# A change to a kernel

A Trainium2 kernel in Tile for eight cores. Each change is traced through the code before it is run; then its result is given, and at the end why.

## The inputs

From the reference program:

~~~python
D_MODEL = 1024
BATCH = 1
SEQ = 512
DEPTH = 2
N_MIXERS = 2
N_A = (DEPTH + 1) // 2
N_B = DEPTH // 2
HG_HEAD_DIM = 128
HG_HEADS = D_MODEL // HG_HEAD_DIM
HG_DIM = HG_HEADS * HG_HEAD_DIM
HG_CHUNK = 64
D_INNER = 2 * D_MODEL
SSM_HEAD_DIM = 64
SSM_HEADS = D_INNER // SSM_HEAD_DIM
SSM_GROUPS = 8
SSM_HPG = SSM_HEADS // SSM_GROUPS
SSM_STATE = 128
SSM_CONV = 5
SSD_CHUNK = 128
GN = SSM_GROUPS * SSM_STATE
CONV_DIM = D_INNER + 2 * GN
B_PROJ = 2 * D_INNER + 2 * GN + 2 * SSM_HEADS
D_FF = ((8 * D_MODEL // 3 + 255) // 256) * 256
FFN_CONV = 3
EPS = 1e-6
kernel_name = "hgrn2_mamba2_convglu_bidir_hybrid"
_first_inputs = setup_float32
_narrow_inputs = setup_float32
~~~

The reference program's inputs, by name, type and shape, before any split over the cores:

~~~text
x: bfloat16 [1, 512, 1024]
norm1_w: bfloat16 [2, 1024]
norm2_w: bfloat16 [2, 1024]
a_w_in: bfloat16 [1, 1024, 5120]
a_lb_logits: bfloat16 [3, 1024]
a_norm_w: bfloat16 [1, 128]
a_w_out: bfloat16 [1, 1024, 1024]
b_w_in: bfloat16 [1, 1024, 6208]
b_conv_w: bfloat16 [1, 5, 4096]
b_conv_b: bfloat16 [1, 4096]
b_dt_bias: bfloat16 [1, 2, 32]
b_a_log: bfloat16 [1, 2, 32]
b_d_skip: bfloat16 [1, 32]
b_norm_w: bfloat16 [1, 2048]
b_w_out: bfloat16 [1, 2048, 1024]
ffn_w_in: bfloat16 [2, 1024, 5632]
ffn_conv_w: bfloat16 [2, 3, 2816]
ffn_conv_b: bfloat16 [2, 2816]
ffn_w_out: bfloat16 [2, 2816, 1024]
final_norm_w: bfloat16 [1024]
~~~

## The kernel

This version passes the check below. Parts that the changes do not touch are left out, as marked.

~~~python
import numpy as np
import ml_dtypes
from concourse import mybir
import concourse.bass as bass
BF = mybir.dt.bfloat16
F32 = mybir.dt.float32
U16 = mybir.dt.uint16
ACT = mybir.ActivationFunctionType
ALU = mybir.AluOpType
G8 = [list(range(8))]
EIGHT = ("core_a", "core_b", "hbm")
EPS = 1e-6
T = 512
TL = 64
KD = 8
def input_shard_spec():
    return {
        "x": (None, EIGHT, None),
        "ffn_conv_w": (None, None, EIGHT),
        "ffn_conv_b": (None, EIGHT),
        "b_norm_w": (None, EIGHT),
    }
def _const_mats():
    p = np.arange(128)[:, None]
    t = np.arange(128)[None, :]
    mats = []
    for d in range(2):
        for h in (64, 32, 16):
            o = t // (2 * h) * (2 * h)
            second = (t - o) >= h
            if d == 0:
                m = np.where(second, (p >= o + h) & (p <= t), (p > t) & (p <= o + h - 1))
            else:
                m = np.where(second, (p >= o + h) & (p < t), (p >= t) & (p <= o + h - 1))
            mats.append(m.astype(np.float32))
        o = t // 16 * 16
        if d == 0:
            b = ((p >= o) & (p <= t)).astype(np.float32) - ((p >= o) & (p <= o + 7))
        else:
            b = ((p >= t) & (p <= o + 15)).astype(np.float32) - ((p >= o + 8) & (p <= o + 15))
        mats += [b, -b]
        if d == 0:
            mats += [(p <= t).astype(np.float32), (p > t).astype(np.float32)]
        else:
            mats += [(p >= t).astype(np.float32), (p < t).astype(np.float32)]
    mats.append((p == t).astype(np.float32))
    c = np.stack(mats, axis=1).astype(ml_dtypes.bfloat16)
    same = (p // 16) == (t // 16)
    mk = np.stack([same & (p <= t), same & (p >= t)], axis=1).astype(np.uint16)
    return np.ascontiguousarray(c), np.ascontiguousarray(mk)
def kernel(tc, ins, outs):
    nc = tc.nc
    V, S, PE, GP, SY = nc.vector, nc.scalar, nc.tensor, nc.gpsimd, nc.sync
    cm, mk = _const_mats()
    cm_d = nc.inline_tensor(cm, name="constmats")
    mk_d = nc.inline_tensor(mk, name="masks16")
    SYNC = mybir.DependencyInfo(mybir.DependencyClass.Sync, mybir.DependencyReason.DATA)
    ENG = mybir.EngineType
    def gate(dma, inst):
        if inst is not None:
            tc.add_manual_dep(dma.ins, inst.ins.name, SYNC, reason="dma window")
        return dma
    def table(name):
        S.preload_act_table_set(name)
    LNEXP, EXPTANH, SILU = "natural_log_exp_and_others", "exp_and_others", "silu_and_others"
    with tc.sbuf_pool(name="sb", bufs=1) as sb, tc.sbuf_pool(name="wk", bufs=2) as wk, \
         tc.psum_pool(name="ps", bufs=8) as ps, \
         tc.manual_schedule(engines={ENG.PE, ENG.Activation, ENG.DVE, ENG.Pool, ENG.SP}):
        def bank(dtype=F32, cols=512, parts=128):
            return ps.tile([parts, cols], dtype, name="bank", tag="bank")
        def rot(shape, dtype, tag):
            small = shape[-1] < 256 and len(shape) == 2
            t = ("sm", 3) if small else (("tf", 7) if dtype == F32 else ("tb", 6))
            return wk.tile(shape, dtype, name=tag, tag=t[0], bufs=t[1])
        xs = sb.tile([64, 1024], BF, name="xs", tag="xs")
        SY.dma_start(out=xs[:], in_=ins["x"][0])
        table(LNEXP)
        pid = SY.partition_id()
        st0 = sb.tile([16, 128], BF, name="st0")
        st1 = sb.tile([32, 128], BF, name="st1")
        st2 = sb.tile([8, 352], BF, name="st2")
        st3 = sb.tile([6, 512], BF, name="st3")
        cmat = sb.tile([128, 15, 128], BF, name="cmat")
        masks = sb.tile([128, 2, 128], U16, name="masks")
        S.dma_start(out=cmat[:, 14], in_=cm_d[:, 14])
        S.dma_start(out=st0[:], in_=ins["norm1_w"].rearrange("l (k p) -> (l k) p", p=128))
        wAo = sb.tile([128, KD, 1024], BF, name="wAo", tag="tBo")
        ident = cmat[:, 14]
        wA = sb.tile([128, KD, 5, 128], BF, name="wA", tag="t12")
        def load_wA(s, after, k0=0, k1=8):
            gate(SY.dma_start(out=wA[:, k0:k1, s], in_=ins["a_w_in"][0, k0 * 128:k1 * 128, bass.ds(pid * 128 + s * 1024, 128)].rearrange("(k p) n -> p k n", p=128)), after)
        load_wA(1, None)
        load_wA(2, None, 0, 6)
        SY.dma_start(out=st1[26:29], in_=ins["a_lb_logits"][:, bass.ds(pid * 128, 128)])
        SY.dma_start(out=st1[0:16], in_=ins["norm2_w"].rearrange("l (k p) -> (l k) p", p=128))
        SY.dma_start(out=st1[16:24], in_=ins["final_norm_w"].rearrange("(k p) -> k p", p=128))
        SY.dma_start(out=st1[24:26], in_=ins["b_norm_w"].rearrange("o (k p) -> (o k) p", p=128))
        SY.dma_start(out=st1[29:30], in_=ins["a_norm_w"][:, :])
        ones = sb.tile([128, 128], BF, name="ones")
        V.memset(ones[:], 1.0)
        zeros = sb.tile([128, 128], BF, name="zeros")
        V.memset(zeros[:], 0.0)
        epsc = sb.tile([128, 1], F32, name="epsc")
        V.memset(epsc[:], EPS)
        cols = sb.tile([128, 64], F32, name="cols")
        hT = sb.tile([128, KD, TL], F32, name="hT")
        uT = sb.tile([128, KD, T], BF, name="uT")
        rsA = sb.tile([128, 8, TL], F32, name="rsA")
        ush = sb.tile([128, KD, TL], BF, name="ush")
        sq = sb.tile([128, KD, TL], BF, name="sq")
        V.memset(sq[:], 0.0)
        wz = sq[:].rearrange("p k t -> p (k t)")
        uTr = uT[:].rearrange("p k (r t) -> p k r t", r=8)
        rsF = rsA[:].rearrange("p r t -> p (r t)")
        def fill(n):
            p = bank()
            for _ in range(n):
                PE.matmul(p[:], lhsT=ones[:], rhs=cmat[:, 0:4].rearrange("p a b -> p (a b)"), start=True, stop=True)
        def make_hw(eng, wofs, a, b):
            eng.tensor_tensor(hw[:, a:b], hT[:, a:b], cols[:, wofs + a:wofs + b].unsqueeze(2).to_broadcast([128, b - a, TL]), ALU.mult)
        def weighted(p, k, i, wofs):
            V.scalar_tensor_tensor(out=ush[:, k], in0=p[:, i * TL:(i + 1) * TL], scalar=cols[:, wofs + k:wofs + k + 1], in1=hw[:, k], op0=ALU.mult, op1=ALU.add)
        def send_h(wofs, piece, pre):
            with tc.collective(replica_groups=G8, shared_outs=[uT[:], rsA[:]], sems=5) as cc:
                ssp = bank()
                def stat(q):
                    for k in (2 * q, 2 * q + 1):
                        PE.matmul(ssp[:, :TL], lhsT=ones[:], rhs=sq[:, k], start=(k == 0), stop=(k == KD - 1))
                for q in range(4):
                    sl = slice(2 * q, 2 * q + 2)
                    p = piece(q)
                    if wofs != 24:
                        for i in range(2):
                            weighted(p, 2 * q + i, i, wofs)
                    src = resid(p, q)
                    if wofs == 24:
                        V.tensor_tensor(ush[:, sl], src, cols[:, wofs + 2 * q:wofs + 2 * q + 2].unsqueeze(2).to_broadcast([128, 2, TL]), ALU.mult)
                    lastsq = S.activation(sq[:, sl], src, ACT.Square)
                    inc = 0
                    for k in (2 * q, 2 * q + 1):
                        inc += cc.remote_dma_broadcast_einops(uTr[:, k], ush[:, k], remote_sem=cc.sems[q], repeat="R p t -> S p R t")
                    cc.wait_inc(cc.sems[q], inc, acquire=[uT[:, sl]])
                    if q > 1:
                        stat(q - 2)
                pre()
                stat(2)
                stat(3)
                lnv = rot([128, TL], F32, "lnv")
                S.activation(lnv[:], ssp[:, :TL], ACT.Ln, scale=1.0 / 1024, bias=epsc[:])
                rstd = rot([128, TL], F32, "rstd")
                last = S.activation(rstd[:], lnv[:], ACT.Exp, scale=-0.5)
                inc = cc.remote_dma_broadcast_einops(rsA[:], rstd[:], remote_sem=cc.sems[4], repeat="R p t -> S p R t")
                cc.wait_inc(cc.sems[4], inc, acquire=[rsA[:]])
            return last, lastsq
        def rs_tok(pool):
            r = pool.tile([128, 2, 4], F32, name="rsT")
            dg = rot([128, T], F32, "dg")
            dgv = dg[:].rearrange("p (z t) -> p z t", z=4)
            V.tensor_tensor(dgv, rsF.rearrange("p (z t) -> p z t", z=4), ident.unsqueeze(1).to_broadcast([128, 4, 128]), ALU.mult)
            V.tensor_reduce(out=r[:, 0], in_=dgv, axis=mybir.AxisListType.X, op=ALU.add)
            V.tensor_scalar(out=r[:, 1], in0=r[:, 0], scalar1=0.5, scalar2=None, op0=ALU.mult)
            return r
        def in_proj(p, w, ks, n=128):
            for k in ks:
                mm = PE.matmul(p[0:n], lhsT=w(k), rhs=uT[:, k], start=(k == 0), stop=(k == KD - 1))
            return mm
        def out_mm(p, lhs_of, rhs_list, d, mid=None):
            n = len(rhs_list)
            d_ = d % (p.shape[-1] // TL)
            o = p[:, d_ * TL:(d_ + 1) * TL]
            for i, (np_, r) in enumerate(rhs_list):
                if mid and i == n - 8:
                    mid()
                mm = PE.matmul(o, lhsT=lhs_of(i, np_, d), rhs=r, start=(i == 0), stop=(i == n - 1))
            return mm
        def resid(p, q):
            sl = slice(2 * q, 2 * q + 2)
            V.tensor_tensor(hT[:, sl], p[:, 0:128].rearrange("p (k t) -> p k t", k=2), hT[:, sl], ALU.add)
            return hT[:, sl]
        def resid_part(p, q0):
            h = hT[:, q0:q0 + 4].rearrange("p k t -> p (k t)")
            return V.tensor_tensor(h, p[:, 0:256], h, ALU.add)
        wFo = sb.tile([128, 8, 3, 1024], BF, name="wFo")
        wF = {}
        def load_wF(l, after, between=lambda: None):
            wF[l] = sb.tile([128, KD, 704], BF, name="wF%d" % l, tag="wF")
            for s in range(2):
                for hh in range(2):
                    gate(SY.dma_start(out=wF[l][:, hh * 4:hh * 4 + 4, s * 352:(s + 1) * 352],
                                      in_=ins["ffn_w_in"][l, hh * 512:(hh + 1) * 512, bass.ds(pid * 352 + s * 2816, 352)].rearrange("(k p) n -> p k n", p=128)), after)
                    between()
        def load_wAo(after, between):
            for a, b in ((0, 2), (2, 4), (4, 6), (6, 8)):
                gate(SY.dma_start(out=wAo[:, a:b], in_=ins["a_w_out"][0, a * 128:b * 128].rearrange("(k p) n -> p k n", p=128)), after)
                between()
        def load_wFo(l, j, after, hhs=range(4)):
            n = 128 if j < 2 else 96
            src = ins["ffn_w_out"][l].rearrange("(r c) n -> c r n", r=8)[j * 128:j * 128 + n]
            for hh in hhs:
                gate(SY.dma_start(out=wFo[0:n, 2 * hh:2 * hh + 2, j], in_=src[:, 2 * hh:2 * hh + 2]), after)
        def load_wFo1(l, j, r, after):
            src = ins["ffn_w_out"][l].rearrange("(r c) n -> c r n", r=8)[j * 128:j * 128 + 128]
            gate(SY.dma_start(out=wFo[:, r, j], in_=src[:, r]), after)
        def load_wFo2(l, half, after, rs_=(0, 4)):
            src = ins["ffn_w_out"][l].rearrange("(r c) n -> c r n", r=8)[256:352]
            cs = slice(512 * half, 512 * half + 512)
            for r in rs_:
                gate(SY.dma_start(out=wFo[0:96, r:r + 4, 2, cs], in_=src[:, r:r + 4, cs]), after)
        wl = {}
        def load_wB(part, after, k0=0, k1=8):
            if part == 0:
                wl["B"] = sb.tile([128, KD, 768], BF, name="wB", tag="t12")
            wB = wl["B"]
            bw = ins["b_w_in"][0]
            for (dst, n, off, mul, a) in ((512, 128, 4096, 128, 0), (640, 128, 5120, 128, 1), (256, 256, 2048, 256, 2), (0, 256, 0, 256, 2)):
                if a == part:
                    gate(SY.dma_start(out=wB[:, k0:k1, dst:dst + n], in_=bw[k0 * 128:k1 * 128, bass.ds(pid * mul + off, n)].rearrange("(k p) n -> p k n", p=128)), after)
        def load_wBo(after):
            wBo = wl["Bo"] = sb.tile([128, 8, 2, 1024], BF, name="wBo", tag="tBo")
            src = ins["b_w_out"][0].rearrange("(r j p) n -> p r j n", r=8, j=2)
            for r in range(8):
                gate(SY.dma_start(out=wBo[:, r], in_=src[:, r]), after)
        warm = bank()
        for _ in range(7):
            PE.matmul(warm[:], lhsT=zeros[:], rhs=wz, start=True, stop=True)
        cp = tc.sbuf_pool(name="la", bufs=1, reuse_waits="tile")
        cur = cp.__enter__()
        xsn = cur.tile([64, 2, 1024], BF, name="xsn", tag="t80")
        xsq, xn = xsn[:, 0], xsn[:, 1]
        x1 = sb.tile([64, 4], F32, name="x1")
        S.activation(xsq[:, 0:512], xs[:, 0:512], ACT.Square, scale=1.0 / 32, accum_out=x1[:, 1:2])
        V.tensor_tensor_reduce(out=xsq[:, 512:1024], in0=xs[:, 512:1024], in1=xs[:, 512:1024], scale=1.0 / 1024, scalar=EPS, op0=ALU.mult, op1=ALU.add, accum_out=x1[:, 2:3])
        S.activation(x1[:, 3:4], x1[:, 1:2], ACT.Ln, bias=x1[:, 2:3])
        S.activation(x1[:, 0:1], x1[:, 3:4], ACT.Exp, scale=-0.5)
        colp = bank(BF, 64)
        PE.transpose(colp[:, 0:16], st0[:], ident[0:16, 0:16])
        PE.matmul(warm[:, 0:360], lhsT=zeros[:], rhs=wz[:, 0:360], start=True, stop=True)
        KL, ABT = [], []
        for d in range(2):
            kl = cur.tile([128, 3, T], BF, name="Kl%d" % d, tag="s4%d" % d)
            GP.memset(kl[:, 2], 0.0)
            ab = cur.tile([128, 4, 128], BF, name="attB%d" % d)
            GP.memset(ab[:], 0.0)
            KL.append(kl)
            ABT.append(ab)
        with tc.collective(replica_groups=G8, shared_outs=[uT[:]], sems=4) as cc:
            def norm_x(a, b):
                V.tensor_scalar(out=xn[:, a:b], in0=xs[:, a:b], scalar1=x1[:, 0:1], scalar2=None, op0=ALU.mult)
            norm_x(0, 256)
            V.tensor_copy(cols[:, 0:16], colp[:, 0:16])
            norm_x(256, 512)
            for q in range(4):
                sl = slice(2 * q, 2 * q + 2)
                if q == 1:
                    norm_x(512, 1024)
                xp = bank(BF, 128)
                for k in range(2):
                    PE.transpose(xp[:, k * TL:(k + 1) * TL], xn[:, (2 * q + k) * 128:(2 * q + k + 1) * 128], ident[0:64, 0:64])
                V.tensor_tensor(ush[:, sl], xp[:].rearrange("p (k t) -> p k t", k=2), cols[:, 2 * q:2 * q + 2].unsqueeze(2).to_broadcast([128, 2, TL]), ALU.mult)
                inc = 0
                for k in (2 * q, 2 * q + 1):
                    inc += cc.remote_dma_broadcast_einops(uTr[:, k], ush[:, k], remote_sem=cc.sems[q], repeat="R p t -> S p R t")
                cc.wait_inc(cc.sems[q], inc, acquire=[uT[:, sl]])
        xp = bank(BF, 512)
        for k in range(KD):
            PE.transpose(xp[:, k * TL:(k + 1) * TL], xs[:, k * 128:(k + 1) * 128], ident[0:64, 0:64])
        for _ in range(3):
            PE.matmul(warm[:], lhsT=zeros[:], rhs=wz, start=True, stop=True)
        hw = sb.tile([128, KD, TL], F32, name="hw", tag="xs")
        for a, b in ((0, 3), (3, 6), (6, 8)):
            g0 = S.copy(hT[:, a:b].rearrange("p k t -> p (k t)"), xp[:, a * TL:b * TL])
        bcb = sb.tile([1, 512], BF, name="bcb")
        dtb = sb.tile([128, 8], BF, name="dtb")
        alog = sb.tile([128, 8], BF, name="alog")
        dsk = sb.tile([128, 4], BF, name="dsk")
        cv = ((0, 256, 0, 256), (256, 384, 2048, 128), (384, 512, 3072, 128))
        small = [lambda: SY.dma_start(out=st2[0:6], in_=ins["ffn_conv_w"].rearrange("l k c -> (l k) c")),
                 lambda: SY.dma_start(out=st2[6:8], in_=ins["ffn_conv_b"][:, :])]
        for (a, b, off, mul) in cv:
            small.append(lambda a=a, b=b, off=off, mul=mul: SY.dma_start(out=st3[0:5, a:b], in_=ins["b_conv_w"][0, :, bass.ds(pid * mul + off, b - a)]))
        for (a, b, off, mul) in cv:
            small.append(lambda a=a, b=b, off=off, mul=mul: SY.dma_start(out=bcb[:, a:b], in_=ins["b_conv_b"][:, bass.ds(pid * mul + off, b - a)]))
        for (a, b, off, mul) in cv:
            small.append(lambda a=a, b=b, off=off, mul=mul: SY.dma_start(out=st3[5:6, a:b], in_=ins["b_conv_b"][:, bass.ds(pid * mul + off, b - a)]))
        wdt = sb.tile([128, KD, 8], BF, name="wdt")
        for i in range(2):
            small.append(lambda i=i: SY.dma_start(out=wdt[:, :, 4 * i:4 * i + 4], in_=ins["b_w_in"][0, :, bass.ds(pid * 4 + 6144 + 32 * i, 4)].rearrange("(k p) n -> p k n", p=128)))
        small.append(lambda: SY.dma_start(out=dsk[:], in_=ins["b_d_skip"][0, bass.ds(pid * 4, 4)].partition_broadcast(128)))
        for d in range(2):
            small.append(lambda d=d: SY.dma_start(out=dtb[:, d * 4:d * 4 + 4], in_=ins["b_dt_bias"][0, d, bass.ds(pid * 4, 4)].partition_broadcast(128)))
            small.append(lambda d=d: SY.dma_start(out=alog[:, d * 4:d * 4 + 4], in_=ins["b_a_log"][0, d, bass.ds(pid * 4, 4)].partition_broadcast(128)))
        small.reverse()
        def some(n):
            for _ in range(n):
                if small:
                    small.pop()()
        load_wA(2, g0, 6, 8)
        load_wA(0, g0)
        some(1)
        SY.dma_start(out=cmat[:, 0:7], in_=cm_d[:, 0:7])
        load_wA(3, g0)
        some(2)
        load_wA(4, g0)
        some(1)
        SY.dma_start(out=cmat[:, 7:14], in_=cm_d[:, 7:14])
        SY.dma_start(out=masks[:], in_=mk_d[:])
        load_wAo(None, lambda: some(2))
        load_wF(0, None, lambda: some(2))
        load_wFo(0, 0, None, range(3))
        vtok = cur.tile([128, 4, 128], BF, name="vtok")
        ogn = cur.tile([128, 8, TL], BF, name="ogn")
        oall = cur.tile([128, 8, TL], BF, name="oall")
        lfT, kk, E, pf, lfs, ee = [], [], [], [], [], []
        w_a = lambda s: (lambda k: wA[:, k, s])
        def expneg(p, cap=float(2.0 ** 60)):
            e = rot([128, T], F32, "ge")
            S.activation(e[:], p[:], ACT.Exp, scale=-1.0)
            V.tensor_scalar(out=e[:], in0=e[:], scalar1=cap, scalar2=None, op0=ALU.min)
            return e
        def sigmoid_of(e):
            l = rot([128, T], F32, "gl")
            S.activation(l[:], e[:], ACT.Ln, bias=1.0)
            sg = rot([128, T], F32, "sg")
            S.activation(sg[:], l[:], ACT.Exp, scale=-1.0)
            return sg
        gb = []
        def f2(d):
            a = rot([128, T], F32, "gla")
            S.activation(a[:], ee[d][:], ACT.Ln, scale=lb, bias=1.0)
            b = rot([128, T], F32, "glb")
            S.activation(b[:], ee[d][:], ACT.Ln, bias=1.0)
            gb.append(b)
            lf = rot([128, T], BF, "glf")
            V.tensor_tensor(lf[:], a[:], b[:], ALU.subtract)
            lfs.append(lf)
        def f3(d):
            tp = bank(BF)
            for I in range(4):
                PE.transpose(tp[:, I * 128:(I + 1) * 128], lfs[d][:, I * 128:(I + 1) * 128], ident)
            lt = cur.tile([128, 4, 128], BF, name="lfT%d" % d)
            V.tensor_copy(lt[:].rearrange("p a b -> p (a b)"), tp[:])
            lfT.append(lt)
        def k_of(d):
            tk = rot([128, T], F32, "tk")
            S.activation(tk[:], gb[d][:], ACT.Exp, scale=-1.0)
            kt = cur.tile([128, T], BF, name="kk%d" % d)
            V.tensor_scalar(out=kt[:], in0=tk[:], scalar1=lbr[:, 3:4], scalar2=lbr[:, 2:3], op0=ALU.mult, op1=ALU.add)
            kk.append(kt)
        def decay(d, m):
            if len(E) == d:
                E.append(cur.tile([128, 7, T], BF, name="E%d" % d, tag="t8%d" % d))
            c0 = bank()
            for I in range(4):
                PE.matmul(c0[:, I * 128:(I + 1) * 128], lhsT=lfT[d][:, I], rhs=cmat[:, 7 * d + m], start=True, stop=True)
            S.activation(E[d][:, m], c0[:], ACT.Exp)
        MORD = (6, 5, 0, 1, 2, 4, 3)
        hs = (64, 32, 16)
        Ql = [cur.tile([128, 3, T], BF, name="Ql%d" % d, tag="s3%d" % d) for d in range(2)]
        Kl = KL
        Qb, Kb, Qf, Kf, Kx = ([cur.tile([128, 3 if n == "Kx" else 4, 128], BF, name="%s%d" % (n, d)) for d in range(2)] for n in ("Qb", "Kb", "Qf", "Kf", "Kx"))
        def scaled(d, m):
            ev = E[d][:, m]
            fl = lambda t: t[:].rearrange("p a b -> p (a b)")
            if m == 6:
                V.tensor_tensor(fl(Kf[d]), kk[d][:], ev, ALU.mult)
            elif m == 5:
                V.tensor_tensor(fl(Qf[d]), qT[:], ev, ALU.mult)
                td = 127 if d == 0 else 0
                Dt = cur.tile([128, 4], F32, name="Dt%d" % d)
                V.tensor_copy(Dt[:], ev.rearrange("p (i t) -> p i t", i=4)[:, :, td])
                kf, kx = Kf[d], Kx[d]
                if d == 0:
                    seq = ((0, kf[:, 0], 1), (2, kf[:, 1], 2), (1, kx[:, 0], 2))
                else:
                    seq = ((0, kf[:, 3], 2), (2, kf[:, 2], 1), (1, kx[:, 0], 1))
                for (o, src, di) in seq:
                    V.tensor_scalar(out=kx[:, o], in0=src, scalar1=Dt[:, di:di + 1], scalar2=None, op0=ALU.mult)
            elif m < 3:
                h = hs[m]
                v5 = lambda ap: ap.rearrange("p (i b x h) -> p i b x h", i=4, x=2, h=h)
                x_q, x_k = (1, 0) if d == 0 else (0, 1)
                V.tensor_tensor(v5(Ql[d][:, m])[:, :, :, x_q], v5(qT[:])[:, :, :, x_q], v5(ev)[:, :, :, x_q], ALU.mult)
                V.tensor_tensor(v5(Kl[d][:, m])[:, :, :, x_k], v5(kk[d][:])[:, :, :, x_k], v5(ev)[:, :, :, x_k], ALU.mult)
            elif m == 4:
                (V if d else GP).tensor_tensor(fl(Kb[d]), kk[d][:], ev, ALU.mult)
            else:
                GP.tensor_tensor(fl(Qb[d]), qT[:], ev, ALU.mult)
        attA = cur.tile([128, 4, T], BF, name="attA", tag="attA")
        pa = []
        def att_off(d):
            for J in range(4):
                if d == 0:
                    pa.append(bank())
                    PE.matmul(pa[J][:, J * 128:(J + 1) * 128], lhsT=zeros[:], rhs=ones[:], start=True, stop=True)
                p = pa[J]
                for I in range(4):
                    if I == J or (I > J) != (d == 0):
                        continue
                    if abs(I - J) == 1:
                        kq = Kf[d][:, J]
                    elif (I, J) in ((2, 0), (1, 3)):
                        kq = Kx[d][:, 0]
                    elif (I, J) in ((3, 0), (0, 3)):
                        kq = Kx[d][:, 1]
                    else:
                        kq = Kx[d][:, 2]
                    PE.matmul(p[:, I * 128:(I + 1) * 128], lhsT=kq, rhs=Qf[d][:, I], start=True, stop=True)
        def att_lev(d, li, J):
            p = pa[J]
            h = hs[li]
            for b in range(64 // h):
                o = b * 2 * h
                c = J * 128 + o
                if d == 0:
                    PE.matmul(p[o:o + h, c + h:c + 2 * h], lhsT=Kl[0][:, li, c:c + h], rhs=Ql[0][:, li, c + h:c + 2 * h], start=True, stop=True)
                elif h > 16:
                    PE.matmul(p[o + h:o + 2 * h, c:c + h], lhsT=Kl[1][:, li, c + h:c + 2 * h], rhs=Ql[1][:, li, c:c + h], start=True, stop=True)
                else:
                    PE.matmul(p[o:o + 2 * h, c:c + h], lhsT=Kl[1][:, li, c:c + 2 * h], rhs=Ql[1][:, li, c:c + h], start=True, stop=True)
        def att_bot(d):
            pb = bank()
            for I in range(4):
                PE.matmul(pb[:, I * 128:(I + 1) * 128], lhsT=Kb[d][:, I], rhs=Qb[d][:, I], start=True, stop=True)
            return pb
        def att_pred(d, pb):
            V.copy_predicated(ABT[d][:], masks[:, d].unsqueeze(1).to_broadcast([128, 4, 128]), pb[:].rearrange("p (a b) -> p a b", a=4))
        with tc.collective(replica_groups=G8, shared_outs=[oall[:]], sems=1) as cc:
            lbr = cur.tile([128, 4], F32, name="lbr")
            lb = lbr[:, 1:2]
            def lower_bound():
# ... lines 431 to 433 left out
                lbm = cur.tile([128, 4], F32, name="lbm")
# ... lines 435 to 437 left out
                lbe = cur.tile([128, 4], F32, name="lbe")
# ... lines 439 to 455 left out
            def vproj(i):
                for k in range(KD):
                    PE.matmul(pv[:, i * 128:(i + 1) * 128], lhsT=uT[:, k, i * 128:(i + 1) * 128], rhs=wA[:, k, 3], start=(k == 0), stop=(k == KD - 1))
# ... lines 459 to 475 left out
            qT = cur.tile([128, T], BF, name="qT")
# ... lines 477 to 508 left out
            H = [slice(0, 256), slice(256, 512)]
            for hh in range(2):
                for J in range(4):
                    if J % 2 == 0:
                        S.copy(attA[:, J, H[hh]], pa[J][:, H[hh]])
                    else:
                        V.tensor_copy(attA[:, J, H[hh]], pa[J][:, H[hh]])
                if hh == 0:
# ... lines 517 to 520 left out
            gsn = cur.tile([128, T], BF, name="gsn")
# ... lines 522 to 552 left out
            ccol = sb.tile([128, 48], F32, name="ccol")
# ... lines 554 to 556 left out
            cbh = sb.tile([128, 4], F32, name="cbh")
            V.tensor_scalar(out=cbh[:], in0=cps[:, 24:48].rearrange("p (j t) -> p j t", t=6)[:, :, 5], scalar1=0.5, scalar2=None, op0=ALU.mult)
            bcbh = sb.tile([1, 512], BF, name="bcbh")
            V.tensor_scalar(out=bcbh[:], in0=bcb[:], scalar1=0.5, scalar2=None, op0=ALU.mult)
            dskf = sb.tile([128, 4], F32, name="dskf")
            mid_og = V.tensor_copy(dskf[:], dsk[:])
            make_hw(V, 16, 0, 8)
            diag = sb.tile([128, 4, 5, 128], BF, name="diag")
            dI = sb.tile([128, 4, 128], BF, name="dI")
        def mk_diag(j):
            for t5 in range(5):
                GP.tensor_scalar(out=diag[:, j, t5], in0=ident, scalar1=ccol[:, 24 + j * 6 + t5:25 + j * 6 + t5], scalar2=0.5, op0=ALU.mult, op1=ALU.mult)
        def mk_dI():
            for hh in range(4):
                GP.tensor_scalar(out=dI[:, hh], in0=ident, scalar1=dskf[:, hh:hh + 1], scalar2=None, op0=ALU.mult)
# ... lines 572 to 574 left out
        def pieceA(q):
            pO = bank(F32, 128)
            for d in (2 * q, 2 * q + 1):
                out_mm(pO, lambda i, n, d: wAo[:, i, d * 128:(d + 1) * 128], [(128, oall[:, r]) for r in range(8)], d)
            return pO
        pgs = []
        def ffn_run(l):
            def run(k0, k1):
                if not k0:
                    pgs[:] = [bank() for _ in range(3)]
                for k in range(k0, k1):
                    in_proj(pgs[0], lambda k: wF[l][:, k, 0:128], (k,), 128)
                    if k < KD - 2:
                        in_proj(pgs[1], lambda k: wF[l][:, k, 128:256], (k,), 128)
            return run
# ... lines 590 to 592 left out
        def ffn(l, npre, gg, hooks):
# ... lines 594 to 597 left out
            hact = fp_.tile([128, 3, T], BF, name="hact")
            hall = fp_.tile([128, 3, 8, TL], BF, name="hall")
# ... lines 600 to 604 left out
            def gate_x(j, n):
                if j == 0:
                    ffn_run(l)(npre, KD)
                else:
                    in_proj(pgs[j], w_g(j, n), range((0, 6, 0)[j], KD), n)
                gx = fp_.tile([128, T], F32, name="gx", bufs=3)
                V.tensor_tensor(gx[0:n], pgs[j][0:n], rsF[0:n], ALU.mult)
                cv = fp_.tile([128, T], F32, name="cv", bufs=3)
                S.activation(cv[0:n], gx[0:n], ACT.Identity, scale=ccol[0:n, j * 8 + l * 3 + 1:j * 8 + l * 3 + 2], bias=ccol[0:n, j * 8 + 6 + l:j * 8 + 7 + l])
                gxs.append(gx)
                cvs.append(cv)
            def gate_c(j, n):
                gx, cv = gxs[j], cvs[j]
                cw = ccol[0:n, j * 8 + l * 3:j * 8 + l * 3 + 3]
                V.scalar_tensor_tensor(out=cv[0:n, 1:T], in0=gx[0:n, 0:T - 1], scalar=cw[:, 0:1], in1=cv[0:n, 1:T], op0=ALU.mult, op1=ALU.add)
                V.scalar_tensor_tensor(out=cv[0:n, 0:T - 1], in0=gx[0:n, 1:T], scalar=cw[:, 2:3], in1=cv[0:n, 0:T - 1], op0=ALU.mult, op1=ALU.add)
                ga = fp_.tile([128, T], F32, name="ga", bufs=3)
                S.activation(ga[0:n], cv[0:n], ACT.Silu)
                gr = fp_.tile([128, T], BF, name="gr", bufs=3)
                gates.append((ga, gr))
            def gate_r(j, n):
                ga, gr = gates[j]
                (GP if j < 2 else V).tensor_tensor(gr[0:n], ga[0:n], rsF[0:n], ALU.mult)
            gate_x(0, 128)
            gate_x(1, 128)
# ... lines 630 to 658 left out
            def piece(q, mid=None):
                return piece_d((2 * q, 2 * q + 1), mid)
            def piece_d(ds, mid=None):
                n = len(ds)
                p2 = bank(F32, TL * n)
                for i, d in enumerate(ds):
                    if i and mid:
                        mid()
                    if d < 4:
                        out_mm(p2, lw2, r2, d)
                    elif n == 1:
                        out_mm(p2, lw, r01 + r2, d, mid)
                    else:
                        out_mm(p2, lw, r01 + r2, d)
                return p2
            piece.ds = piece_d
            return piece, fpool
        piece, fpool = ffn(0, 2, gF, (lambda g: (make_hw(GP, 8, 4, 8), mk_diag(2), mk_diag(3), load_wFo1(0, 1, 0, gQ), load_wFo1(0, 1, 1, g), load_wFo(0, 1, g, range(1, 4)), load_wFo2(0, 0, g)), lambda g: load_wFo2(0, 1, g, (0,)), lambda g: (load_wFo2(0, 1, g, (4,)), load_wB(0, g)), lambda g: load_wB(1, g, 0, 5)))
        wB = wl["B"]
        w_b = lambda j: (lambda k: wB[:, k, 256 + j * 128:256 + (j + 1) * 128])
        pBC = []
        def bc_run(a, b):
            if not a:
                pBC[:] = [bank(), bank()]
            for k in range(a, b):
                for p, j, kq in ((pBC[0], 2, k), (pBC[1], 3, k - 4)):
                    if 0 <= kq < KD:
                        PE.matmul(p[:], lhsT=w_b(j)(kq), rhs=uT[:, kq], start=(kq == 0), stop=(kq == KD - 1))
# ... lines 687 to 700 left out
        xraw = cur.tile([128, 4, T + 4], BF, name="xraw")
        V.memset(xraw[:, :, 0:2], 0.0)
        V.memset(xraw[:, :, T + 2:T + 4], 0.0)
        def raw(j, p):
            return V.tensor_tensor(xraw[:, j, 2:T + 2], p[:], rsF, ALU.mult)
        rsT = None
        L = cur.tile([128, 8, T], BF, name="Lm")
        yall = cur.tile([128, 2, 8, TL], BF, name="yall")
        xtok = cur.tile([128, 4, 256], BF, name="xtok")
        x4 = xtok[:].rearrange("p z (h c) -> p z h c", h=4)
        xd = cur.tile([128, 2, 4, 256], BF, name="xd")
        zg = cur.tile([128, 4, 256], BF, name="zg")
        Rm = cur.tile([128, 8, 4, 128], BF, name="Rm", tag="rm")
        Hin = cur.tile([128, 2, 4, 256], BF, name="Hin")
        Ufw, Sfw, Ubw, Sbw = cmat[:, 5], cmat[:, 6], cmat[:, 12], cmat[:, 13]
        def xconv(hz):
            pxt = bank()
            for zz in range(2):
                z = hz * 2 + zz
                for j in range(2):
                    o = pxt[:, zz * 256 + j * 128:zz * 256 + (j + 1) * 128]
                    for t5 in range(5):
                        PE.matmul(o, lhsT=xraw[:, j, z * 128 + t5:z * 128 + t5 + 128], rhs=diag[:, j, t5], start=(t5 == 0), stop=False)
                    PE.matmul(o, lhsT=ones[0:1, :], rhs=bcbh[:, j * 128:(j + 1) * 128], start=False, stop=True)
            thx = rot([128, T], F32, "th")
            S.activation(thx[:], pxt[:], ACT.Tanh)
            V.scalar_tensor_tensor(out=xtok[:, hz * 2:hz * 2 + 2].rearrange("p a b -> p (a b)"), in0=thx[:], scalar=1.0, in1=pxt[:], op0=ALU.add, op1=ALU.mult)
        def xdt(*zz):
            for z in zz:
                for d in range(2):
                    GP.tensor_tensor(xd[:, d, z].rearrange("p (h c) -> p h c", h=4), x4[:, z],
                                     dt[:, z, 4 * d:4 * d + 4].unsqueeze(2).to_broadcast([128, 4, 64]), ALU.mult)
        def bconv(j):
            pcv = bank()
            for t5 in range(5):
                PE.matmul(pcv[:], lhsT=diag[:, j, t5], rhs=xraw[:, j, t5:t5 + T], start=(t5 == 0), stop=(t5 == 4))
            vb = rot([128, T], F32, "vb")
            th2 = rot([128, T], F32, "th")
            S.activation(th2[:], pcv[:], ACT.Tanh, bias=cbh[:, j:j + 1])
            S.activation(vb[:], pcv[:], ACT.Identity, bias=cbh[:, j:j + 1])
            res = cur.tile([128, T], BF, name="bc%d" % j)
            V.scalar_tensor_tensor(out=res[:], in0=th2[:], scalar=1.0, in1=vb[:], op0=ALU.add, op1=ALU.mult)
            return res
        def lmat(h):
            pl = bank()
            PE.matmul(pl[:], lhsT=Sfw, rhs=Rm[:, h].rearrange("p a b -> p (a b)"), start=True, stop=False)
            PE.matmul(pl[:], lhsT=Sbw, rhs=Rm[:, 4 + h].rearrange("p a b -> p (a b)"), start=False, stop=True)
            S.activation(L[:, h], pl[:], ACT.Exp)
        with tc.collective(replica_groups=G8, shared_outs=[yall[:]], sems=2) as cc:
            dtx = cur.tile([128, 4, 8], F32, name="dtx")
            thz = cur.tile([128, 4, 256], BF, name="thz")
            aB = cur.tile([128, 8], F32, name="aB")
# ... lines 753 to 766 left out
            dta = cur.tile([128, 4, 8], F32, name="dta")
# ... lines 768 to 771 left out
            dt = cur.tile([128, 4, 8], F32, name="dt")
            V.scalar_tensor_tensor(out=dt[:], in0=dtx[:], scalar=0.0, in1=dta[:], op0=ALU.max, op1=ALU.add)
            laf = cur.tile([128, 4, 8], F32, name="laf")
            V.scalar_tensor_tensor(out=laf[:], in0=dt[:], scalar=-1.0, in1=aB[:].unsqueeze(1).to_broadcast([128, 4, 8]), op0=ALU.mult, op1=ALU.mult)
            lab = cur.tile([128, 4, 8], BF, name="lab")
            V.tensor_copy(lab[:], laf[:])
            def rmat(hd):
                m = Ufw if hd < 4 else Ubw
                S.activation(Rm[:, hd, 2], m, ACT.Copy, scale=laf[:, 2, hd:hd + 1])
                for z in (0, 1):
                    V.tensor_scalar(out=Rm[:, hd, z], in0=m, scalar1=laf[:, z, hd:hd + 1], scalar2=None, op0=ALU.mult)
            for hd in (0, 4, 1, 5, 2, 6, 3, 7):
                GP.tensor_scalar(out=Rm[:, hd, 3], in0=(Ufw if hd < 4 else Ubw), scalar1=laf[:, 3, hd:hd + 1], scalar2=None, op0=ALU.mult)
            def zgate(z):
                pz = bank(F32, 256)
                for k in range(KD):
                    PE.matmul(pz[:], lhsT=uT[:, k, z * 128:(z + 1) * 128], rhs=wB[:, k, 0:256], start=(k == 0), stop=(k == KD - 1))
                S.activation(thz[:, z], pz[:], ACT.Tanh, scale=rsT[:, 1, z:z + 1])
                V.scalar_tensor_tensor(out=zg[:, z], in0=thz[:, z], scalar=1.0, in1=pz[:], op0=ALU.add, op1=ALU.mult)
# ... lines 791 to 793 left out
            BT = bconv(2)
# ... lines 795 to 800 left out
            dec = cur.tile([128, 5, 4, 8], F32, name="dec")
# ... lines 802 to 808 left out
            sA = cur.tile([128, 2, 4, 4], F32, name="sA")
            sB = cur.tile([128, 2, 3, 4], F32, name="sB")
# ... lines 811 to 813 left out
            for d in range(2):
                hd = slice(4 * d, 4 * d + 4)
                a, t = ((0, 1) if d == 0 else (2, 1))
                V.tensor_tensor(sB[:, d, 0:2], sA[:, d, a:a + 2], dec[:, 2, t:t + 2, hd], ALU.mult)
            V.tensor_tensor(sB[:, 0, 2], sB[:, 0, 0], dec[:, 2, 2, 0:4], ALU.mult)
            V.tensor_tensor(sB[:, 1, 2], sB[:, 1, 1], dec[:, 2, 1, 4:8], ALU.mult)
            xs1 = cur.tile([128, 2, 6, 256], BF, name="xs1")
# ... lines 821 to 829 left out
            CT = bconv(3)
# ... lines 831 to 838 left out
            Btok = cur.tile([128, 4, 128], BF, name="Btok")
# ... lines 840 to 845 left out
            CB = rot([128, T], BF, "CB")
            S.copy(CB[:], pcb[:])
            CBm = cur.tile([128, 2, T], BF, name="CBm")
            for d, m in enumerate((Ufw, Ubw)):
                V.tensor_tensor(CBm[:, d].rearrange("p (a b) -> p a b", a=4), CB[:].rearrange("p (a b) -> p a b", a=4), m.unsqueeze(1).to_broadcast([128, 4, 128]), ALU.mult)
            def lm(z):
                zs = slice(z * 128, (z + 1) * 128)
                for d in range(2):
                    (GP if z > 2 else V).tensor_tensor(L[:, 4 - 4 * d:8 - 4 * d, zs], L[:, 0:4, zs], CBm[:, d, zs].unsqueeze(1).to_broadcast([128, 4, 128]), ALU.mult)
            srcs = {(0, 1): ((0, 0),), (0, 2): ((1, 1), (0, 3)), (1, 1): ((2, 1), (3, 4)), (1, 0): ((1, 0), (2, 3), (3, 5)),
                    (1, 2): ((3, 2),), (0, 3): ((2, 2), (1, 4), (0, 5))}
            def states(d, zt):
                lst = srcs[(d, zt)]
                ph = bank(F32, 256)
                for i, (z, e) in enumerate(lst):
                    PE.matmul(ph[:], lhsT=Btok[:, z], rhs=xs1[:, d, e], start=(i == 0), stop=(i == len(lst) - 1))
                S.copy(Hin[:, d, zt], ph[:])
            late = cur.tile([128, 4, 4, 256], BF, name="late", tag="rm")
            off, yz = late[:, 0:2], late[:, 2]
            yT = late[:, 3].rearrange("p a b -> p (a b)").rearrange("p (j t) -> p j t", j=2)
            ssy = cur.tile([128, 4], F32, name="ssy")
            yrs = cur.tile([128, 4], F32, name="yrs")
            drs = cur.tile([128, 4, 128], BF, name="drs")
            pys = {}
            def offs(z):
                zs = slice(z * 128, (z + 1) * 128)
                for d in range(2):
# ... lines 873 to 876 left out
                    if z == 3:
                        for h in range(4):
                            S.activation(off[:, d, z, h * 64:(h + 1) * 64], pf_[:, h * 64:(h + 1) * 64], ACT.Copy, scale=dec[:, 3 + d, z, 4 * d + h:4 * d + h + 1])
                    else:
                        V.tensor_tensor(off[:, d, z].rearrange("p (h c) -> p h c", h=4), pf_[:].rearrange("p (h c) -> p h c", h=4),
                                        dec[:, 3 + d, z, 4 * d:4 * d + 4].unsqueeze(2).to_broadcast([128, 4, 64]), ALU.mult)
            def ymm(z):
                zs = slice(z * 128, (z + 1) * 128)
                py = bank(F32, 256)
                ops = []
                for h in range(4):
                    cs = slice(h * 64, (h + 1) * 64)
                    ops += [(py[:, cs], dI[:, h], xtok[:, z, cs]), (py[:, cs], L[:, 4 + h, zs], xd[:, 0, z, cs]), (py[:, cs], L[:, h, zs], xd[:, 1, z, cs])]
                ops += [(py[:], ident, off[:, d, z]) for d in range(2) if (d, z) in srcs]
                for i, (o, a, b) in enumerate(ops):
                    PE.matmul(o, lhsT=a, rhs=b, start=(i == 0), stop=(i == len(ops) - 1))
                pys[z] = py
            def yout(z):
                V.scalar_tensor_tensor(out=yz[:, z], in0=pys[z][:], scalar=rsT[:, 1, z:z + 1], in1=zg[:, z], op0=ALU.mult, op1=ALU.mult)
                scr = rot([128, 256], BF, "scr")
                if z == 3:
                    V.tensor_tensor_reduce(out=scr[:], in0=yz[:, z], in1=yz[:, z], scale=1.0, scalar=0.0, op0=ALU.mult, op1=ALU.add, accum_out=ssy[:, z:z + 1])
                else:
                    S.activation(scr[:], yz[:, z], ACT.Square, accum_out=ssy[:, z:z + 1])
            def ynorm():
                S.activation(yrs[:], ssy[:], ACT.Ln, scale=1.0 / 256, bias=epsc[:])
                S.activation(yrs[:], yrs[:], ACT.Exp, scale=-0.5)
                for z in range(4):
                    V.tensor_scalar(out=drs[:, z], in0=ident, scalar1=yrs[:, z:z + 1], scalar2=None, op0=ALU.mult)
            def ytr(a):
                pts = [bank(F32, 256), bank(F32, 256)]
                for j in range(2):
                    for z in (a, a + 1):
                        PE.matmul(pts[j][:, (z - a) * 128:(z - a + 1) * 128], lhsT=yz[:, z, j * 128:(j + 1) * 128], rhs=drs[:, z], start=True, stop=True)
                return pts
            def yev(a, pts):
                ts = slice(a * 128, a * 128 + 256)
                V.tensor_scalar(out=yT[:, 0, ts], in0=pts[0][:], scalar1=cols[:, 40:41], scalar2=None, op0=ALU.mult)
                S.activation(yT[:, 1, ts], pts[1][:], ACT.Copy, scale=cols[:, 41:42])
# ... lines 916 to 954 left out
        def pieceB(q):
            pM = bank(F32, 128)
            for d in (2 * q, 2 * q + 1):
                out_mm(pM, lambda i, n, d: wBo[:, i % 8, i // 8, d * 128:(d + 1) * 128], rB, d)
            return pM
# ... lines 960 to 963 left out
        every = sb.tile([128, 4, 1024], BF, name="every", tag="tBo")
        rsE = sb.tile([128, 4, 1], F32, name="rsE")
        fs = sb.tile([64, 1], F32, name="fs")
        fl_ = sb.tile([64, 1], F32, name="fl")
        split4 = lambda ap: ap.rearrange_multi_partition("(p a) f -> p a f", a=4)
        ROWS = "R p a f -> S (R p) a f"
        pieces = ((0, 1), (2, 3), (4, 5), (6,), (7,))
        with tc.collective(replica_groups=G8, shared_outs=[every[:], rsE[:]], sems=6) as cc:
            ssp = bank()
            def fin_a(q, mid=None):
                ds = pieces[q]
                sl = slice(ds[0], ds[-1] + 1)
                p = piece.ds(ds, mid)
                src = hT[:, sl]
                if len(ds) == 1:
                    weighted(p, ds[0], 0, 32)
                V.tensor_tensor(src, p[:].rearrange("p (k t) -> p k t", k=len(ds)), src, ALU.add)
                if len(ds) > 1:
                    V.tensor_tensor(ush[:, sl], src, cols[:, 32 + ds[0]:33 + ds[-1]].unsqueeze(2).to_broadcast([128, len(ds), TL]), ALU.mult)
                S.activation(sq[:, sl], src, ACT.Square)
            def fin_b(q):
                ds = pieces[q]
                fp = bank(BF, 128 * len(ds), 64)
                for i, k in enumerate(ds):
                    PE.transpose(fp[:, i * 128:(i + 1) * 128], ush[:, k], ident)
                for k in ds:
                    PE.matmul(ssp[0:64, 0:1], lhsT=sq[:, k], rhs=ones[:, 0:1], start=(k == 0), stop=(k == KD - 1))
                cs = slice(ds[0] * 128, (ds[-1] + 1) * 128)
                ftq = ftoks[q]
                V.tensor_copy(ftq[:], fp[:])
                inc = cc.remote_dma_broadcast_einops(every[:, :, cs], split4(ftq[:]), remote_sem=cc.sems[q], repeat=ROWS)
                cc.wait_inc(cc.sems[q], inc, acquire=[every[:, :, cs]])
# ... lines 996 to 1008 left out
        fin = sb.tile([128, 4, 1024], BF, name="fin", tag="t12")
        orows = outs[0][0].rearrange("(p a) f -> p a f", a=4)
        def scaled_out(eng, a, c0=0, c1=1024):
            o, i = fin[:, a, c0:c1], every[:, a, c0:c1]
            if eng is S:
                S.activation(o, i, ACT.Copy, scale=rsE[:, a])
            else:
                V.tensor_scalar(out=o, in0=i, scalar1=rsE[:, a], scalar2=None, op0=ALU.mult)
            return lambda q: q.dma_start(out=orows[:, a, c0:c1], in_=o)
# ... lines 1018 to 1027 left out
~~~

## The check

Each version is built for the chip and then run in the instruction-level simulator with its race detector on. The run must end, and the outputs must be finite and agree with the reference within bounds. A version can fail by a data race, a semaphore race, a deadlock, NaN or inf, wrong values, a read of memory that it has not written, or a refusal by the build. The simulator fills memory that was never written with NaN and refuses most reads of bytes that still belong to an earlier tile. Tile gives a tile its slot at its first write; tiles of one tag take their slots in the order in which the code first writes them, while other ready work may be reordered; a deadlock over slots is found when the kernel is built. The race detector takes semaphore waits and drains, with what follows from them, as order. Queue order serves between TensorE's matmuls and transposes, except in the row-tile case below; on another engine it does not order a compute instruction's write after an earlier compute instruction's read, whatever the distance. It also counts as data races, when nothing orders them, two engines on one PSUM bank and 32-partition quadrant, reads included; two matmuls from different row tiles of one tiling mode into one bank and quadrant; and two Pool instructions in which different Q7 cores both read or both write the same 16 partitions, the cores being counted from each operand's start partition. A wait on an engine's compute instruction covers its earlier compute instructions. Most reads of SBUF or PSUM bytes last written under another tensor's name are refused, padding included.

## Change 1, to the kernel above

~~~diff
--- before.py
+++ after.py
@@ -213,7 +213,8 @@
             wB = wl["B"]
             bw = ins["b_w_in"][0]
             for (dst, n, off, mul, a) in ((512, 128, 4096, 128, 0), (640, 128, 5120, 128, 1), (256, 256, 2048, 256, 2), (0, 256, 0, 256, 2)):
-                if a == part:
+                ks = ((k0, k1),) if a != 2 or dst == 0 else ((0, 4), (4, 8))
+                for k0, k1 in ks if a == part else ():
                     gate(SY.dma_start(out=wB[:, k0:k1, dst:dst + n], in_=bw[k0 * 128:k1 * 128, bass.ds(pid * mul + off, n)].rearrange("(k p) n -> p k n", p=128)), after)
         def load_wBo(after):
             wBo = wl["Bo"] = sb.tile([128, 8, 2, 1024], BF, name="wBo", tag="tBo")
~~~

### Trace

1. The diff has one hunk, inside `load_wB`.
   - The guard `if a == part:` becomes a line choosing `ks` and a loop `for k0, k1 in ks if a == part else ():`.
   - It touches tile `wB` (`[128, KD, 768]` BF, pool `sb`, tag `t12`), the source slice of `b_w_in`, and the number of DMAs on the SP queue for part 2.
   - No PSUM bank, tag, tile shape or explicit semaphore changes.

2. Syntax and binding. The `for` header parses as iterating over `(ks if a == part else ())`. Its targets `k0, k1` are the function's own parameters, since a plain `for` loop opens no new scope. An iteration that runs overwrites them; an empty one leaves them alone.

3. Part 0, called as `load_wB(0, g)`, enters with k0=0, k1=8.
   - Tuple `(512, 128, 4096, 128, 0)`: a=0, so `ks = ((0, 8),)`. One DMA goes to `wB[:, 0:8, 512:640]`, and k0, k1 are rebound to the same values.
   - The other three tuples iterate over `()`.
   - This is the same single transfer as before, and the tile is still created by `if part == 0`.

4. Part 1, called as `load_wB(1, g, 0, 5)`: the second tuple gives `ks = ((0, 5),)` and one DMA to `wB[:, 0:5, 640:768]`. The rest is empty. The call bringing k 5 to 8 is not in the printed lines, but a call with (5, 8) would pass through in the same way. Nothing changes here.

5. Part 2, traced with the defaults k0=0, k1=8. The call itself is in left-out lines, so its arguments are treated as open.
   - Tuples one and two: a is 0 and 1, so the loops are empty and k0=0, k1=8 remain.
   - Tuple three, `(256, 256, 2048, 256, 2)`: a=2 and dst=256, so `ks = ((0, 4), (4, 8))`. First trip: `wB[:, 0:4, 256:512]` from `bw[0:512]`. Last trip: `wB[:, 4:8, 256:512]` from `bw[512:1024]`. Shapes match, [128, 4, 256] on both sides, and the two pieces cover columns 256:512 exactly once. On exit k0=4, k1=8.
   - Tuple four, `(0, 256, 0, 256, 2)`: dst is 0, so `ks = ((k0, k1),)`, evaluated now, after the rebinding. It is `((4, 8),)`. The single DMA writes `wB[:, 4:8, 0:256]`.

6. Do other arguments at the hidden call rescue columns 0:256 for k 0 to 3? Tuple three always ends with (4, 8), whatever was passed, because its pieces are literals. Every part-2 call therefore writes only k 4 to 7 of columns 0:256. Parts 0 and 1 write columns 512:768 only. Nothing in `load_wB` now writes `wB[:, 0:4, 0:256]`, and it is the routine that fills this tile.

7. Who reads those bytes? `zgate` runs `for k in range(KD)` with `rhs=wB[:, k, 0:256]`, so k=0 is its very first matmul for each z. The x columns read through `w_b(0)` and `w_b(1)` (256:512) are complete, as are the B and C columns of `bc_run`, given the unseen remainder of part 1. The gap reaches `zgate` alone.

8. What lies in the bytes? A row of `wB` is 768 × 2 = 1536 bytes per k. The gap is bytes 0–511, 1536–2047, 3072–3583 and 4608–5119 of the slot. Tag `t12` was held earlier by `wA`, 8·5·128·2 = 10240 bytes, loaded through `load_wA`. All four ranges lie inside it; slot tail 10240–12287, which `wA` never covered, is not involved. So `zgate` would read bytes last written under the name `wA`. The check refuses that before any finite but wrong product could be compared.

9. Remaining places.
   - Ordering of the extra DMA: its target is disjoint from the other pieces, and `gate` attaches the same dependency. The pieces are disjoint, so no race arises between pieces. Whether the halves land in order is immaterial.
   - Engine rules: the source has contiguous 256-element runs and SBUF dim 0 is the 128 partitions, which agrees with the Trainium skill's SBUF page: an operand's partitions come from dim 0 alone.
   - Space is unchanged.

10. Weighing. One fault is found and it is certain on every schedule: the loop variables leak from the x tuple into the z tuple, leaving half of the z weights unloaded. No fault of another kind precedes it. The expected failure is the first `zgate` matmul being refused for reading bytes that still belong to `wA`.

Verdict before the run: it reads memory that it has not written, or goes out of bounds (chance of passing: 2 in 100).

### Result

The version read memory that it had not written, or went out of bounds.

~~~text
concourse.bass_interp.WorkerFailure: Worker process crashed during simulation: 1 (exit code 1), 2 (exit code 1), 3 (exit code 1), 4 (exit code 1), 5 (exit code 1), 6 (exit code 1), 7 (exit code 1), 8 (exit code 1)
Worker 1 raised RuntimeError: Attempt to read data for sbuf tensor wB_944 (id: 109) accessed memory that's potentially conflicting with
- wA_119 (line 89, id: 14)
(The other workers' errors are in this exception's `raised`, and on stderr.)
~~~

## Trying a fix

Steps 5 and 6 found this fault. The message names wB_944 against wA_119, the tag t12 pair of step 8. The rebound k0=4 leaves wB[:, 0:4, 0:256] unwritten. The repair must keep the parameters k0 and k1 intact across tuples, so the inner loop needs names of its own.

~~~diff
--- before.py
+++ after.py
@@ -215,6 +215,6 @@
             for (dst, n, off, mul, a) in ((512, 128, 4096, 128, 0), (640, 128, 5120, 128, 1), (256, 256, 2048, 256, 2), (0, 256, 0, 256, 2)):
                 ks = ((k0, k1),) if a != 2 or dst == 0 else ((0, 4), (4, 8))
-                for k0, k1 in ks if a == part else ():
-                    gate(SY.dma_start(out=wB[:, k0:k1, dst:dst + n], in_=bw[k0 * 128:k1 * 128, bass.ds(pid * mul + off, n)].rearrange("(k p) n -> p k n", p=128)), after)
+                for ka, kb in ks if a == part else ():
+                    gate(SY.dma_start(out=wB[:, ka:kb, dst:dst + n], in_=bw[ka * 128:kb * 128, bass.ds(pid * mul + off, n)].rearrange("(k p) n -> p k n", p=128)), after)
         def load_wBo(after):
             wBo = wl["Bo"] = sb.tile([128, 8, 2, 1024], BF, name="wBo", tag="tBo")
~~~

With ka and kb as loop names, the fourth tuple sees the call's own k0 and k1, so with the defaults columns 0:256 are loaded for all eight k, and columns 256:512 stay split in two. The remaining risk is the hidden part 2 call: if it is made in k ranges, the literal halves would be loaded more than once. One more DMA on the SP queue takes no space. A pass is likely. Chance of passing: 93 in 100.

The patched version passed the check.

The pass confirms that separate loop names close the gap and that the split load of columns 256:512 runs clean in the simulator; the patched version was not run on a chip. The patch cures the fault, since all eight k rows of columns 0:256 are loaded again, and it gives up nothing of the change. The literals (0, 4) and (4, 8) still ignore k0 and k1, which matters only if the left-out part 2 call passes ranges.

## Why change 1 failed

The deciding rule, that most reads of bytes last written under another tensor's name are refused, is the check's and the message's. That a `for` target rebinds a parameter of the same name is Python's rule. Before the change the lines were safe because `if a == part:` only read k0 and k1, so each tuple saw the values of the call.

That the refused reader is a `zgate` matmul is likely, since the message prints no instruction. A chip would be harmed too (not run): by the code, the z gate would multiply by stale `wA` weights.

The trace in hindsight. The forecast was right. Steps 5 and 6 decided it, and both hold: `ks` is evaluated after the rebinding, and the literal pieces fix (4, 8) whatever the call passes. The byte ranges and sizes of step 8 hold when recounted. The part 2 call and the rest of part 1 lay in left-out lines; step 6 made the first immaterial to the fault. The patched version, which still splits the load of columns 256:512, settles that the extra DMA does no harm in the simulator. The message settles that the stale bytes are those of `wA`.

To carry over. When an edit adds a Python loop inside another loop, check whether its targets rebind a name, a parameter included, that a later trip of the outer loop still reads, and recount which slices of the tile are then written.
